# A change to a kernel

A Trainium2 kernel in raw Bass. Each change is traced through the code before it is run; then its result is given, and at the end why.

## The inputs

From the reference program:

~~~python
D_MODEL = 2048
BATCH = 1
SEQ = 256
DEPTH = 1
N_HEADS = 16
QK_NOPE_DIM = 128
QK_ROPE_DIM = 64
V_HEAD_DIM = 128
Q_LORA_RANK = 768
KV_LORA_RANK = 512
CONV_CHANNELS = D_MODEL
CONV_WIDTH = 31
CONV_PAD = CONV_WIDTH // 2
D_FF = 5632
ROPE_THETA = 10000.0
NORM_EPS = 1e-6
Q_BLOCK = 128
POS_OFFSET_MAX = 1024
COLS_CONV = 2 * CONV_CHANNELS
COLS_QDOWN = Q_LORA_RANK
COLS_KVDOWN = KV_LORA_RANK
COLS_KROPE = QK_ROPE_DIM
COLS_GATE_CONV = D_MODEL
COLS_GATE_MLA = D_MODEL
IN_COLS = COLS_CONV + COLS_QDOWN + COLS_KVDOWN + COLS_KROPE + COLS_GATE_CONV + COLS_GATE_MLA
IN_SPLITS = list(np.cumsum([COLS_CONV, COLS_QDOWN, COLS_KVDOWN, COLS_KROPE, COLS_GATE_CONV]).tolist())
kernel_name = "hybrid_conformer_mla_gated_encoder"
~~~

The reference program's inputs, by name, type and shape:

~~~text
x: float32 [1, 256, 2048]
positions: int32 [1, 256]
ffn1_norm_g: float32 [1, 2048]
ffn1_w_gate: float32 [1, 2048, 5632]
ffn1_w_up: float32 [1, 2048, 5632]
ffn1_w_down: float32 [1, 5632, 2048]
mix_norm_g: float32 [1, 2048]
w_in: float32 [1, 2048, 9536]
conv_w_dw: float32 [1, 31, 2048]
conv_b_dw: float32 [1, 2048]
conv_ln_g: float32 [1, 2048]
conv_ln_b: float32 [1, 2048]
conv_w_pw_out: float32 [1, 2048, 2048]
mla_q_norm_g: float32 [1, 768]
mla_w_uq: float32 [1, 768, 3072]
mla_kv_norm_g: float32 [1, 512]
mla_w_ukv: float32 [1, 512, 4096]
mla_w_o: float32 [1, 2048, 2048]
w_out: float32 [1, 2048, 2048]
ffn2_norm_g: float32 [1, 2048]
ffn2_w_gate: float32 [1, 2048, 5632]
ffn2_w_up: float32 [1, 2048, 5632]
ffn2_w_down: float32 [1, 5632, 2048]
final_norm_g: float32 [2048]
~~~

## The kernel

This version passes the check below. Parts that the changes do not touch are left out, as marked.

~~~python
from contextlib import ExitStack
import numpy as np
import concourse.bass as bass
from concourse import mybir
F32 = mybir.dt.float32
F32R = mybir.dt.float32r
I32 = mybir.dt.int32
ALU = mybir.AluOpType
ACT = mybir.ActivationFunctionType
AX = mybir.AxisListType
P = 128
T = 256
D = 2048
KT = D // P
D_FF = 5632
FT = D_FF // P
N_HEADS = 16
PAIRS = N_HEADS // 2
ROPE = 64
KV_RANK = 512
Q_RANK = 768
KVT = KV_RANK // P
QT = Q_RANK // P
TAPS = 31
PAD = TAPS // 2
HEAD_DIM = P + ROPE
SOFTMAX_SCALE = float(HEAD_DIM) ** -0.5
EPS = 1e-6
WIDE = 512
DEEP = 2
SLOTS = 4
UNIT = WIDE * DEEP
AHEAD = SLOTS
HALVED = 3
ROUNDER = 1.5 * 2.0 ** 23
PI_BELOW = 3.1415925
TWO_PI_PARTS = (6.25, 17.0 / 512.0, -1.7821788787841797e-05, 3.968374073792802e-09)
class Group:
    def __init__(self, kind, stage, i, width, deep, u0):
        self.kind, self.stage, self.i, self.width, self.deep, self.u0 = kind, stage, i, width, deep, u0
        self.n = deep // DEEP
        self.last = u0 + self.n - 1
        self.pair = 0
        self.act_before = 0
        self.dve_before = 0
        self.turn = 0
        self.turns = 0
class Turn:
    def __init__(self, hi_before, lo_before, hi, lo):
        self.hi_before, self.lo_before, self.hi, self.lo = hi_before, lo_before, hi, lo
ON_ACT = ("gate", "glu_gate", "sig_conv", "sig_mla")
TURNS = {"up": (2, 1, 1), "resid": (2, 2, 2), "glu": (2, 1, 0), "kv": (2, 2, 2), "q1": (2, 2, 2),
         "qrope": (2, 1, 1), "merge": (2, 1, 1)}
TURN_AFTER = {"kv": 4, "q1": 5}
LATE_TURN_AFTER = 11
class Plan:
    def __init__(self):
        self.groups, self.turns, self.units = [], [], []
# ... lines 59 to 123 left out
    def more_turns(self, n, hi, lo):
        first = len(self.turns)
        for _ in range(n):
            self.turns.append(Turn(self.his, self.los, hi, lo))
            self.his += hi
            self.los += lo
        return first
    def stage(self, name):
        return [g for g in self.groups if g.stage == name]
    def at(self, name):
        return self.stage(name)[0].u0
def encoder(nc, streams, xt_in, x_in, pos_in, gains_in, final_in, taps_in, const_in, freq_in, out):
    plan = Plan()
    groups, turns, units = plan.groups, plan.turns, plan.units
    n_units = len(units)
    H0 = plan.heads
    M0 = plan.at("mla_out")
    with ExitStack() as ctx:
        def sb(name, shape, dt=F32, stack=ctx):
            return stack.enter_context(nc.sbuf_tensor(name, shape, dt))
        def sem(name):
            return ctx.enter_context(nc.semaphore(name))
# ... lines 146 to 162 left out
        taps = sb("taps", [P, KT, TAPS + 1])
# ... lines 164 to 190 left out
        active = prod[:, :, :].rearrange("p a (b t) -> p (a b) t", b=2)
        sb("before_hidden", [P, 256])
        outs = ExitStack()
        hidden = sb("hidden", [P, FT, 2, T], F32R, outs)
        final_gain = sb("final_gain", [P, D], F32, outs)
        outs.close()
        outs = ExitStack()
        x0_squares = sb("x0_squares", [P, 2, D], F32, outs)
        sb("before_xt", [P, FT * 2 * T - KT * T - 2 * D], F32, outs)
        xt = sb("xt", [P, KT, T], F32, outs)
        outs.close()
        padded = sb("padded", [P, KT, T + 2 * PAD])
        conv = padded[:, :, PAD:PAD + T]
        sb("before_attn", [P, 32])
        outs = ExitStack()
        attn = sb("attn", [P, KT, 2, T], F32R, outs)
        outs.close()
        outs = ExitStack()
        scratch = sb("scratch", [P, PAIRS, 4, T], F32, outs)
        outs.close()
        conv_acc = scratch[:, 4:8, 1, :]
        conv_prod = (scratch[:, 4:8, 2, :], scratch[:, 4:8, 3, :])
        merged = sb("merged", [P, KT, 2, T], F32R)
        sig_conv = sb("sig_conv", [P, 2, D])
        outs = ExitStack()
        cq_raw = sb("cq_raw", [P, 2, Q_RANK], F32, outs)
        kr = sb("kr", [P, 2, ROPE], F32, outs)
        kr_cos = sb("kr_cos", [P, 2, ROPE], F32, outs)
        kr_sin = sb("kr_sin", [P, 2, ROPE], F32, outs)
        k_rot = sb("k_rot", [P, 2, 2, ROPE], F32, outs)
        outs.close()
        sig_mla = sb("sig_mla", [P, 2, D])
        outs = ExitStack()
        ln_squares = sb("ln_squares", [P, KT, T], F32, outs)
        ln_mean = sb("ln_mean", [P, T], F32, outs)
        ln_var = sb("ln_var", [P, T], F32, outs)
        ln_root = sb("ln_root", [P, T], F32, outs)
        ln_rstd = sb("ln_rstd", [P, T], F32, outs)
        outs.close()
        c_kv = sb("c_kv", [P, KVT, 2, T], F32R)
        c_q = sb("c_q", [P, QT, 2, T], F32R)
        k_rope = sb("k_rope", [P, 2, 2, T], F32R)
        value = sb("value", [P, 2, 2, 2 * P], F32R)
        averager = sb("averager", [P, P])
        gain = {}
        at = 0
        for name, n in (("ffn1", KT), ("mix", KT), ("ffn2", KT), ("ln_g", KT), ("ln_b", KT), ("q", QT), ("kv", KVT)):
            gain[name] = gains[:, at:at + n, :]
            at += n
        bank = [ctx.enter_context(nc.psum_tensor(f"bank{n}", [P, WIDE], F32)) for n in range(6)]
        turned_bank = [ctx.enter_context(nc.psum_tensor(f"turned{n}", [P, WIDE], F32)) for n in range(2)]
# ... lines 242 to 251 left out
        small_loaded = sem("small_loaded")
# ... lines 253 to 258 left out
        turned = sem("turned")
        turn_hi = sem("turn_hi")
        turn_lo = sem("turn_lo")
        x0_squared = sem("x0_squared")
        squared = sem("squared")
        var_ready = sem("var_ready")
        root_ready = sem("root_ready")
        factor_ready = sem("factor_ready")
        stat_step = sem("stat_step")
        scaled = sem("scaled")
        table_input = sem("table_input")
        table_loaded = sem("table_loaded")
        xt_hi = sem("xt_hi")
        xt_lo = sem("xt_lo")
        pos_float = sem("pos_float")
        angle_step = sem("angle_step")
        angle_ready = sem("angle_ready")
        trig_ready = sem("trig_ready")
        cleared = sem("cleared")
        tap_made = sem("tap_made")
        tap_done = sem("tap_done")
        key_step = sem("key_step")
        query_step = sem("query_step")
        q_hi = sem("q_hi")
        k_hi = sem("k_hi")
        v_hi = sem("v_hi")
        q_copied = sem("q_copied")
        k_copied = sem("k_copied")
        v_copied = sem("v_copied")
        scores_ready = sem("scores_ready")
        max_step = sem("max_step")
        max_ready = sem("max_ready")
        exp_ready = sem("exp_ready")
        inv_ready = sem("inv_ready")
        probs_ready = sem("probs_ready")
        value_summed = sem("value_summed")
        head_hi = sem("head_hi")
        head_lo = sem("head_lo")
        channels_summed = sem("channels_summed")
        centered = sem("centered")
        ln_squared = sem("ln_squared")
        ln_rooted = sem("ln_rooted")
        ln_scaled = sem("ln_scaled")
# ... lines 302 to 310 left out
        def banks(g):
            return bank[2 * g.pair], bank[2 * g.pair + 1]
        def columns_of(g):
            return slice(WIDE * g.i, WIDE * (g.i + 1))
        def freed(g):
            return (by_act, g.act_before + 2) if g.kind in ON_ACT else (by_dve, g.dve_before + 2)
        def turn_freed(n):
            t = turns[n]
            return (turn_lo, t.lo_before + t.lo) if t.lo else (turn_hi, t.hi_before + t.hi)
        STAT = {"x0": 1, "mix": 2, "kv": 3, "q": 4, "ffn2": 5, "final": 6}
        SQUARED = {"mix": 8, "kv": 10, "q": 12, "ffn2": 20, "final": 28}
        NEXT_STAT = {"ffn1_down": "mix", "w_out": "ffn2", "ffn2_down": "final"}
        FACTOR_OF = {"ffn1_up": "x0", "conv_in": "mix", "ffn2_up": "ffn2"}
        NEXT_GAIN = {"ffn1_down": "mix", "w_out": "ffn2"}
        FACTOR = {"ffn1_down": 0.5, "w_out": 1.0, "ffn2_down": 0.5}
        KV_END, Q_END = plan.stage("latents")[0].last, plan.stage("latents")[2].last
        MIX_END = plan.stage("ffn1_down")[-1].last
        FFN2_END = plan.stage("w_out")[-1].last
        D1 = plan.at("ffn1_down")
        TAIL = n_units - SLOTS
        HALF = D // 2
        BY_DVE = 1216
        X0_AT, OPEN_AT = 12, 16
        LN_SUMS, LN_CENTER, LN_DEVIATE, LN_SQUARES = M0 + 9, M0 + 15, M0 + 16, M0 + 18
        LN_VAR, LN_FACTOR, LN_SCALE, LN_OPEN = M0 + 24, M0 + 25, M0 + 26, M0 + 27
        MEAN_AT, VAR_AT = M0 + 10, M0 + 20
        CONV0, QR0 = plan.at("conv_in") + 22, plan.at("q_rope")
        SPARE, GATES = plan.stage("latents")[1].u0 + 4, plan.at("conv_gate") + 12
        N_TAPS = 4 * TAPS
        def taps_due(u):
            n = int(0.85 * max(0, min(u, SPARE) - CONV0) + 0.5 * max(0, min(u, GATES) - SPARE)
                    + max(0, min(u, QR0) - GATES)) + int(0.65 * max(0, u - H0 - 4))
            open_groups = sum(u >= g.last + 7 for g in plan.stage("conv_in") if g.kind == "glu")
            return min(n, TAPS * open_groups, N_TAPS)
        def by_scalar(t):
            return t % 3 != 1
        def taps_made(n):
            return 4 * sum(by_scalar(m % TAPS) for m in range(n + 1))
        def taps_done(n):
            return sum(0 if m % TAPS == 0 else 1 if by_scalar(m % TAPS) else 4 for m in range(n + 1))
        CONV_DONE = taps_done(N_TAPS - 1)
        block = ctx.enter_context(nc.Block())
        @block.sync
        def _(sp):
            def load(u):
                stage, at, n = units[u]
                if u >= SLOTS:
                    sp.wait_ge(lo_ready, u + 1 - SLOTS)
                sp.dma_start(raw[:, u % SLOTS, 0:n], streams[stage][at, :, 0:n]).then_inc(raw_loaded[u % SLOTS], 16)
            def load_xt(u):
                k = slice(DEEP * u, DEEP * (u + 1))
                sp.dma_start(xt[:, k, :], xt_in[:, k, :]).then_inc(xt_loaded[u], 16)
            def load_half(u, r):
                stage, at, n = units[u]
                cols = slice(r * WIDE, (r + 1) * WIDE)
                sp.dma_start(raw[:, u, cols], streams[stage][at, :, cols]).then_inc((first_loaded, raw_loaded)[r][u], 16)
            load_half(0, 0)
            sp.dma_start(xt[:, 0, :], xt_in[:, 0, :]).then_inc(xt_first, 16)
            sp.dma_start(gains[:, :, :], gains_in).then_inc(gains_loaded, 16)
            load_half(0, 1)
            sp.dma_start(xt[:, 1, :], xt_in[:, 1, :]).then_inc(xt_loaded[0], 16)
            for u in range(1, KT // DEEP):
                if u < HALVED:
                    load_half(u, 0)
                    load_xt(u)
                    load_half(u, 1)
                else:
                    load_xt(u)
                    load(u)
            sp.dma_start(identity[:, :], const_in).then_inc(small_loaded, 16)
            sp.dma_start(taps[:, :, :], taps_in).then_inc(small_loaded, 16)
            sp.dma_start(freq[:, :, :], freq_in).then_inc(small_loaded, 16)
            sp.dma_start(pos_i[:, :], pos_in).then_inc(small_loaded, 16)
            for u in range(KT // DEEP, n_units):
                if u == plan.at("ffn2_up") + 8:
                    sp.wait_ge(unit_used, plan.at("ffn2_up"))
                    sp.dma_start(final_gain[:, :], final_in).then_inc(final_loaded, 16)
                load(u)
                if X0_AT - 4 <= u < X0_AT:
                    cols = slice(WIDE * (u - X0_AT + 4), WIDE * (u - X0_AT + 5))
                    sp.dma_start(x[:, :, cols], x_in[:, :, cols]).then_inc(x_loaded, 16)
            sp.wait_ge(out_by_dve, 1)
            sp.dma_start(out[:, 0, 0:HALF], x[:, 0, 0:HALF]).then_inc(stored, 16)
            sp.wait_ge(out_by_act, 1)
            sp.dma_start(out[:, 0, HALF:D], x[:, 0, HALF:D]).then_inc(stored, 16)
            for n in range(2):
                cols = slice(BY_DVE // 2 * n, BY_DVE // 2 * (n + 1))
                sp.wait_ge(out_by_dve, n + 2)
                sp.dma_start(out[:, 1, cols], x[:, 1, cols]).then_inc(stored, 16)
            sp.wait_ge(stored, 80)
        @block.scalar
        def _(act):
            def round_unit(u):
                n = units[u][2]
                j = u % SLOTS
                act.wait_ge(raw_loaded[j], 16 * (u // SLOTS + 1))
                if u >= SLOTS:
                    act.wait_ge(unit_used, u + 1 - SLOTS)
                act.activation(w_hi[:, j, 0:n], raw[:, j, 0:n], ACT.Copy).then_inc(hi_ready, 1)
            def take_root(name):
                act.wait_ge(var_ready, STAT[name])
                act.activation(root[:, :], var[:, :], ACT.Sqrt).then_inc(root_ready, 1)
            def raise_x(k):
                act.activation(h[:, k, 0, :], xt[:, k, :], ACT.Copy, scale=gain["ffn1"][:, k, :]).then_inc(xt_hi, 1)
# ... lines 415 to 429 left out
            def square(src, dst, acc, kept=1):
                if squares[0] > kept:
                    act.wait_ge(squared, squares[0] - kept)
                squares[0] += 1
                act.activation(dst, src, ACT.Square, accum_out=acc).then_inc(squared, 1)
# ... lines 435 to 469 left out
            def take_turns(n):
                g = groups[n]
                for b in range(g.turns):
                    t = turned_bank[(g.turn + b) % 2]
                    act.wait_ge(turned, g.turn + b + 1)
                    pair = t[:, :].rearrange("p (b t) -> p b t", b=2)
                    k = 2 * b + (0 if g.kind in ("kv", "q1") else 4 * g.i)
                    if g.kind in ("up", "merge", "qrope"):
                        dst = {"up": hidden, "merge": merged, "qrope": q_rope}[g.kind]
                        act.activation(dst[:, k:k + 2, 0, :], pair, ACT.Copy).then_inc(turn_hi, 1)
                    elif g.kind in ("resid", "kv", "q1"):
                        dst, col = {"kv": (c_kv, "kv"), "q1": (c_q, "q"), "resid": (h, NEXT_GAIN.get(g.stage))}[g.kind]
                        for r in range(2):
                            act.activation(dst[:, k + r, 0, :], pair[:, r, :], ACT.Copy,
                                           scale=gain[col][:, k + r, :]).then_inc(turn_hi, 1)
                    elif g.kind == "glu":
                        act.activation(conv[:, k:k + 2, :], pair, ACT.Copy).then_inc(turn_hi, 1)
            def take_late_turns():
                act.wait_ge(turned, plan.q_turn + 1)
                for r in range(2):
                    act.activation(c_q[:, 4 + r, 0, :], turned_bank[plan.q_turn % 2][:, r * T:(r + 1) * T], ACT.Copy,
                                   scale=gain["q"][:, 4 + r, :]).then_inc(turn_hi, 1)
                t = turned_bank[plan.k_turn % 2]
                act.wait_ge(turned, plan.k_turn + 1)
                act.wait_ge(cleared, 4)
                for j in range(2):
                    rows = slice(ROPE * j, ROPE * (j + 1))
                    act.activation(k_rope[rows, j, 0, :], t[rows, 0:T], ACT.Copy).then_inc(turn_hi, 1)
            def make_tap(n):
                i, t = n // TAPS, n % TAPS
                if not by_scalar(t):
                    return
                if t == 0:
                    g = plan.stage("conv_in")[2 * i + 1]
                    act.wait_ge(turn_hi, turns[g.turn + 1].hi_before + 1)
                    act.wait_ge(cleared, 4)
                    if n:
                        act.wait_ge(tap_done, taps_done(n - 1))
                    for r in range(4):
                        m = 4 * i + r
                        act.activation(conv_acc[:, r, :], padded[:, m, 0:T], ACT.Identity, scale=taps[:, m, 0:1],
                                       bias=taps[:, m, TAPS:TAPS + 1]).then_inc(tap_made, 1)
                    return
                made = taps_made(n) // 4 - 1 - (i + 1)
# ... lines 514 to 516 left out
                for r in range(4):
                    m = 4 * i + r
                    act.activation(conv_prod[made % 2][:, r, :], padded[:, m, t:t + T], ACT.Copy,
                                   scale=taps[:, m, t:t + 1]).then_inc(tap_made, 1)
            def attend_exp(p):
                for j in range(2):
                    act.wait_ge(max_ready, 2 * p + j + 1)
                    for q in range(2):
                        act.activation(probs[:, j, q * T:(q + 1) * T], scores[j][:, q * T:(q + 1) * T], ACT.Exp,
                                       bias=row_max[:, j, q:q + 1], scale=SOFTMAX_SCALE,
                                       accum_out=row_sum[:, j, q:q + 1]).then_inc(exp_ready, 1)
            def attend_scale(p):
                for j in range(2):
                    act.wait_ge(inv_ready, 2 * p + j + 1)
                    for q in range(2):
                        cols = slice(q * T, (q + 1) * T)
                        act.activation(probs[:, j, cols], probs[:, j, cols], ACT.Copy,
                                       scale=row_inv[:, j, q:q + 1]).then_inc(probs_ready, 1)
            def attend_turn(p):
                for j in range(2):
                    n = plan.probs_turn + 2 * p + j
                    act.wait_ge(turned, n + 1)
                    act.activation(probs_t[:, j, :], turned_bank[n % 2][:, :], ACT.Copy).then_inc(turn_hi, 1)
            def attend_out(p):
                act.wait_ge(value_summed, p + 1)
                if p == 4:
                    act.wait_ge(tap_done, CONV_DONE)
                for j in range(2):
                    act.activation(attn[:, 2 * p + j, 0, :], out_bank[:, j * T:(j + 1) * T], ACT.Copy).then_inc(head_hi, 1)
            def keep_queries(s):
                act.wait_ge(unit_used, H0 + 4 * s + 2)
                if s:
                    act.wait_ge(scores_ready, 2 * s)
                act.activation(q_nope[:, :, 0, :], q_bank[:, :].rearrange("p (j t) -> p j t", j=2), ACT.Copy).then_inc(q_hi, 1)
            def keep_keys(s):
                act.wait_ge(unit_used, H0 + 4 * s + 3)
                if s:
                    act.wait_ge(scores_ready, 2 * s)
                act.activation(k_nope[:, :, 0, :], k_bank[:, :].rearrange("p (j t) -> p j t", j=2), ACT.Copy).then_inc(k_hi, 1)
            def keep_values(s):
                act.wait_ge(unit_used, H0 + 4 * s + 4)
                if s > 1:
                    act.wait_ge(value_summed, s - 1)
                act.activation(value[:, s % 2, :, :].rearrange("p k d -> p (k d)"), v_bank[:, :], ACT.Copy).then_inc(v_hi, 1)
            def keep_mean():
                act.wait_ge(turned, plan.mean_turn + 1)
                act.activation(ln_mean[:, :], turned_bank[plan.mean_turn % 2][:, 0:T], ACT.Copy).then_inc(turn_hi, 1)
            def deviate(i):
                act.wait_ge(centered, i + 1)
                act.activation(ln_squares[:, 4 * i:4 * i + 4, :], conv[:, 4 * i:4 * i + 4, :],
                               ACT.Square).then_inc(ln_squared, 1)
            def ln_take_root():
                t = turns[plan.var_turn]
                act.wait_ge(turn_lo, t.lo_before + t.lo)
                act.activation(ln_root[:, :], ln_var[:, :], ACT.Sqrt).then_inc(ln_rooted, 1)
            def open_channels(n):
                act.wait_ge(ln_scaled, n // 2 + 1)
                if n > 1:
                    act.wait_ge(ln_lo, n - 1)
                for r in range(2):
                    k = 2 * n + r
                    act.activation(active[:, k % 4, :], conv[:, k, :], ACT.Silu, scale=gain["ln_g"][:, k, :],
                                   bias=gain["ln_b"][:, k, :]).then_inc(ln_opened, 1)
            act.wait_ge(table_input, 1)
            act.activation(table[:, :], total[:, :], ACT.Copy).then_inc(table_loaded, 1)
            for u in range(n_units):
# ... lines 583 to 637 left out
                if u == n_units - SLOTS:
                    act.wait_ge(table_loaded, 1)
                    act.wait_ge(small_loaded, 64)
                    act.activation(table[:, :], identity[:, 0:2], ACT.Sqrt).then_inc(table_loaded, 1)
            g = groups[-1]
# ... lines 643 to 654 left out
        def _(pe):
            def multiply(dst, fixed, moving, first, last):
                fixed_hi, fixed_lo = fixed
                moving_hi, moving_lo = moving
                pe.matmul(dst, fixed_hi, moving_hi, start=first, stop=False)
                pe.matmul(dst, fixed_hi, moving_lo, start=False, stop=False)
                return pe.matmul(dst, fixed_lo, moving_hi, start=False, stop=last)
            def turn(n, src, first_column):
                if n > 1:
                    pe.wait_ge(*turn_freed(n - 2))
                for r in range(2):
                    for tt in range(2):
                        c = first_column + r * P
                        last = pe.transpose(turned_bank[n % 2][:, r * T + tt * P:r * T + (tt + 1) * P],
                                            src[:, tt, c:c + P], identity[:, :])
                last.then_inc(turned, 1)
            def turn_group(n):
                g = groups[n]
                if n == 1:
                    pe.wait_ge(small_loaded, 64)
                if g.kind in ("up", "glu", "resid"):
                    pe.wait_ge(by_dve, g.dve_before + 2)
# ... lines 677 to 688 left out
            def late_turns():
                pe.wait_ge(scaled, 4)
                turn(plan.q_turn, cq_raw, 4 * P)
                n = plan.k_turn
                pe.wait_ge(*turn_freed(n - 2))
                pe.wait_ge(key_step, 7)
                for tt in range(2):
                    last = pe.transpose(turned_bank[n % 2][:, tt * P:(tt + 1) * P],
                                        k_rot[:, tt, :, :].rearrange("p d c -> p (d c)"), identity[:, :])
                last.then_inc(turned, 1)
            def low_turned(stage, kinds, k):
                g = [g for g in plan.stage(stage) if g.kind in kinds][k // 4]
                t = turns[g.turn + k % 4 // 2]
                return t.lo_before + t.lo
            STATIONARY = {"ffn1_up": h, "ffn1_down": hidden, "conv_in": h, "latents": h, "conv_gate": h,
# ... lines 704 to 754 left out
            def open_tile(u, r, k, dst, hi, lo):
                a, b = slice(0, P), slice(P, T)
                pe.wait_ge(*((first_hi, u + 1), (hi_ready, u + 1))[r])
                pe.wait_ge(xt_hi, k + 1)
                pe.matmul(dst[0][:, :], h[:, k, 0, a], hi, start=k == 0, stop=False)
                pe.matmul(dst[1][:, :], h[:, k, 0, b], hi, start=k == 0, stop=False)
                pe.wait_ge(*((first_lo, u + 1), (lo_ready, u + 1))[r])
                pe.matmul(dst[0][:, :], h[:, k, 0, a], lo, start=False, stop=False)
                pe.matmul(dst[1][:, :], h[:, k, 0, b], lo, start=False, stop=False)
                pe.wait_ge(xt_lo, k + 1)
                pe.matmul(dst[0][:, :], h[:, k, 1, a], hi, start=False, stop=False)
                return pe.matmul(dst[1][:, :], h[:, k, 1, b], hi, start=False, stop=False)
            def last_units():
                g = groups[-1]
                for tt in range(2):
                    tokens = slice(tt * P, (tt + 1) * P)
                    for u in range(TAIL, n_units):
                        if tt == 0:
                            pe.wait_ge(lo_ready, u + 1)
                        for r in range(DEEP):
                            k = DEEP * (u - g.u0) + r
                            cols = slice(r * WIDE, (r + 1) * WIDE)
                            last = multiply(banks(g)[tt][:, :], (hidden[:, k, 0, tokens], hidden[:, k, 1, tokens]),
                                            (w_hi[:, u % SLOTS, cols], w_lo[:, u % SLOTS, cols]), False, k == g.deep - 1)
                        if tt == 1:
                            last.then_inc(unit_used, 1)
                    if tt == 0:
                        last.then_inc(first_tile_done, 1)
            def attend_scores(p):
                pe.wait_ge(q_copied, p + 1)
                pe.wait_ge(k_copied, p + 1)
                g = plan.stage("q_rope")[p // 4]
                pe.wait_ge(turn_lo, turns[g.turn + p % 4 // 2].lo_before + 1)
                if p:
                    pe.wait_ge(exp_ready, 4 * p)
# ... lines 790 to 800 left out
            def attend_turn(p):
                for j in range(2):
                    n = plan.probs_turn + 2 * p + j
                    pe.wait_ge(*turn_freed(n - 2))
                    pe.wait_ge(probs_ready, 4 * p + 2 * j + 2)
                    for q in range(2):
                        for k in range(2):
                            last = pe.transpose(turned_bank[n % 2][:, k * T + q * P:k * T + (q + 1) * P],
                                                probs[:, j, q * T + k * P:q * T + (k + 1) * P], identity[:, :])
                    last.then_inc(turned, 1)
# ... lines 811 to 826 left out
            def block_of(u, k):
                cols = slice(k * P, (k + 1) * P)
                return w_hi[:, u % SLOTS, cols], w_lo[:, u % SLOTS, cols]
            def head_pair(s):
                u = H0 + 4 * s
                if s:
                    attend_scores(s - 1)
                pe.wait_ge(q_copied, s) if s else pe.wait_ge(*freed(groups[plan.first_mla - 2]))
                for j in range(2):
                    pe.wait_ge(lo_ready, u + j + 1)
# ... lines 837 to 844 left out
                pe.wait_ge(lo_ready, u + 3)
                pe.wait_ge(k_copied, s) if s else pe.wait_ge(*freed(groups[plan.first_mla - 2]))
                for j in range(2):
                    for k in range(KVT):
# ... lines 849 to 851 left out
                pe.wait_ge(lo_ready, u + 4)
                pe.wait_ge(v_copied, s) if s else pe.wait_ge(*freed(groups[plan.first_mla - 1]))
                slot = (u + 3) % SLOTS
                for tt in range(2):
# ... lines 856 to 863 left out
            def turn_after(u):
                if u in plan.turn_at:
                    turn_group(plan.turn_at[u])
            def average(t, summed):
                pe.wait_ge(cleared, 5)
                pe.wait_ge(channels_summed, summed)
                pe.wait_ge(*turn_freed(t - 2))
                pe.matmul(turned_bank[t % 2][:, 0:T], averager[:, :], row_sums[:, 0, :], start=True,
                          stop=True).then_inc(turned, 1)
            u = 0
            while u < TAIL:
                if H0 <= u < M0:
                    head_pair((u - H0) // 4)
                    u += 4
                    continue
                if u == M0:
                    attend_scores(PAIRS - 1)
                if u in plan.starts:
                    wait_banks(plan.starts[u])
                    g = groups[plan.starts[u]]
                wide_unit(u, g)
                turn_after(u)
                if u == Q_END + LATE_TURN_AFTER:
                    late_turns()
                if u == M0:
                    attend_values(PAIRS - 2)
                if u == M0 + 3:
                    attend_turn(PAIRS - 1)
                if u == M0 + 4:
                    attend_values(PAIRS - 1)
                if u == MEAN_AT:
                    average(plan.mean_turn, 5)
                if u == VAR_AT:
                    average(plan.var_turn, 10)
                u += 1
            last_units()
        @block.vector
        def _(dve):
            st = [0]
            def linked(ins):
                st[0] += 1
                ins.then_inc(stat_step, 1)
                dve.wait_ge(stat_step, st[0])
            def split_unit(u):
                n, j = units[u][2], u % SLOTS
                dve.wait_ge(hi_ready, u + 1)
                dve.tensor_tensor(w_lo[:, j, 0:n], raw[:, j, 0:n], w_hi[:, j, 0:n], ALU.subtract).then_inc(lo_ready, 1)
            def lower_x(k):
                dve.wait_ge(xt_hi, k + 1)
                dve.scalar_tensor_tensor(out=h[:, k, 1, :], in0=xt[:, k, :], scalar=gain["ffn1"][:, k, :],
                                         in1=h[:, k, 0, :], op0=ALU.mult, op1=ALU.subtract).then_inc(xt_lo, 1)
            def open_unit(u):
                dve.wait_ge(first_hi, u + 1)
                dve.tensor_tensor(w_lo[:, u, 0:WIDE], raw[:, u, 0:WIDE], w_hi[:, u, 0:WIDE], ALU.subtract).then_inc(first_lo, 1)
                lower_x(DEEP * u)
                dve.wait_ge(hi_ready, u + 1)
                dve.tensor_tensor(w_lo[:, u, WIDE:UNIT], raw[:, u, WIDE:UNIT], w_hi[:, u, WIDE:UNIT],
                                  ALU.subtract).then_inc(lo_ready, 1)
                lower_x(DEEP * u + 1)
            def variance(name, parts, dim):
                stat = STAT[name]
                if name == "x0":
                    dve.wait_ge(x0_squared, 2)
                else:
                    dve.wait_ge(squared, SQUARED[name])
                src = sums[:, stat, :, 0]
                if parts > 1:
                    linked(dve.tensor_reduce(total[:, :], sums[:, stat, :, 0:parts], AX.X, ALU.add))
                    src = total[:, :]
                dve.tensor_scalar(var[:, :], src, 1.0 / dim, EPS, ALU.mult, ALU.add).then_inc(var_ready, 1)
            def factor(name, dst):
                n = STAT[name]
                dve.wait_ge(var_ready, n)
                dve.wait_ge(root_ready, n)
                linked(dve.reciprocal(dst[:, :], root[:, :]))
                linked(dve.tensor_tensor(root[:, :], dst[:, :], dst[:, :], ALU.mult))
                linked(dve.tensor_tensor(root[:, :], root[:, :], var[:, :], ALU.mult))
                linked(dve.tensor_scalar(root[:, :], root[:, :], -0.5, 1.5, ALU.mult, ALU.add))
                dve.tensor_tensor(dst[:, :], dst[:, :], root[:, :], ALU.mult).then_inc(factor_ready, 1)
                dve.wait_ge(factor_ready, n)
            prod_turns = [0]
            def prod_free(g):
                if prod_turns[0]:
                    dve.wait_ge(turned, prod_turns[0])
                prod_turns[0] = g.turn + g.turns
# ... lines 949 to 996 left out
            def rotate_queries(g, b):
                def heads_of(ap):
                    return ap.rearrange("p (n c) -> p n c", c=ROPE)
                half = ROPE // 2
                prod_free(g)
                for tt in range(2):
# ... lines 1003 to 1006 left out
                    dve.tensor_tensor(sines[:, :, 0:half], src[:, :, half:ROPE],
                                      sin[:, None, 0:half].to_broadcast((P, 8, half)), ALU.mult).then_inc(query_step, 1)
                    dve.tensor_tensor(sines[:, :, half:ROPE], src[:, :, 0:half],
                                      sin[:, None, half:ROPE].to_broadcast((P, 8, half)), ALU.mult).then_inc(by_dve, 1)
                for tt in range(2):
                    dve.wait_ge(query_step, 6 * g.i + 4)
                    dve.wait_ge(by_dve, g.dve_before + tt + 1)
                    dve.tensor_tensor(prod[:, tt, :], prod[:, tt, :], opened[:, tt, :], ALU.add).then_inc(query_step, 1)
            def rotate_keys():
                half = ROPE // 2
                dve.wait_ge(trig_ready, 1)
                dve.wait_ge(key_step, 2)
                dve.tensor_tensor(kr_cos[:, :, :], kr[:, :, :], trig[:, :, 1, :], ALU.mult).then_inc(key_step, 1)
                dve.tensor_tensor(kr_sin[:, :, 0:half], kr[:, :, half:ROPE], trig[:, :, 0, 0:half],
                                  ALU.mult).then_inc(key_step, 1)
                dve.tensor_tensor(kr_sin[:, :, half:ROPE], kr[:, :, 0:half], trig[:, :, 0, half:ROPE],
                                  ALU.mult).then_inc(key_step, 1)
                dve.wait_ge(key_step, 5)
                for d in range(2):
                    dve.tensor_tensor(k_rot[:, :, d, :], kr_cos[:, :, :], kr_sin[:, :, :], ALU.add).then_inc(key_step, 1)
            def take_turns(n):
                g = groups[n]
                for b in range(g.turns):
# ... lines 1030 to 1034 left out
                    if g.kind in ("up", "merge", "qrope"):
                        dst = {"up": hidden, "merge": merged, "qrope": q_rope}[g.kind]
                        dve.wait_ge(turn_hi, t.hi_before + 1)
                        dve.tensor_tensor(dst[:, k:k + 2, 1, :], pair, dst[:, k:k + 2, 0, :],
                                          ALU.subtract).then_inc(turn_lo, 1)
                    else:
                        dst, col = {"kv": (c_kv, "kv"), "q1": (c_q, "q"), "resid": (h, NEXT_GAIN.get(g.stage))}[g.kind]
                        dve.wait_ge(turn_hi, t.hi_before + t.hi)
                        for r in range(2):
                            dve.scalar_tensor_tensor(out=dst[:, k + r, 1, :], in0=pair[:, r, :], scalar=gain[col][:, k + r, :],
                                                     in1=dst[:, k + r, 0, :], op0=ALU.mult,
                                                     op1=ALU.subtract).then_inc(turn_lo, 1)
            def take_late_turns():
                dve.wait_ge(turn_hi, turns[plan.q_turn].hi_before + 2)
                for r in range(2):
                    dve.scalar_tensor_tensor(out=c_q[:, 4 + r, 1, :], in0=turned_bank[plan.q_turn % 2][:, r * T:(r + 1) * T],
                                             scalar=gain["q"][:, 4 + r, :], in1=c_q[:, 4 + r, 0, :], op0=ALU.mult,
                                             op1=ALU.subtract).then_inc(turn_lo, 1)
                dve.wait_ge(turn_hi, turns[plan.k_turn].hi_before + 2)
                for j in range(2):
                    rows = slice(ROPE * j, ROPE * (j + 1))
                    dve.tensor_tensor(k_rope[rows, j, 1, :], turned_bank[plan.k_turn % 2][rows, 0:T], k_rope[rows, j, 0, :],
                                      ALU.subtract).then_inc(turn_lo, 1)
            def clear_once():
                dve.memset(padded[:, :, 0:PAD], 0.0).then_inc(cleared, 1)
                dve.memset(padded[:, :, PAD + T:T + 2 * PAD], 0.0).then_inc(cleared, 1)
                dve.memset(k_rope[ROPE:P, 0, :, :].bitcast(F32), 0.0).then_inc(cleared, 1)
                dve.memset(k_rope[0:ROPE, 1, :, :].bitcast(F32), 0.0).then_inc(cleared, 1)
                dve.memset(averager[:, :], 1.0 / D).then_inc(cleared, 1)
            def laps_of_angles():
                dve.wait_ge(small_loaded, 64)
                dve.wait_ge(turned, plan.stage("ffn1_up")[-1].turn + 2)
                dve.tensor_copy(pos_f[:, :], pos_i[:, :]).then_inc(pos_float, 1)
                dve.wait_ge(pos_float, 1)
# ... lines 1069 to 1077 left out
            def reduced_angles():
                src = angle
                for c in TWO_PI_PARTS:
                    linked(dve.scalar_tensor_tensor(out=trig[:, :, :, :], in0=laps[:, :, :, :], scalar=-c,
                                                    in1=src[:, :, :, :], op0=ALU.mult, op1=ALU.add))
                    src = trig
                linked(dve.tensor_scalar(trig[:, :, 1, :], trig[:, :, 1, :], 0.5 * np.pi, None, ALU.add))
                dve.tensor_scalar(trig[:, :, :, :], trig[:, :, :, :], -PI_BELOW, PI_BELOW, ALU.max,
                                  ALU.min).then_inc(angle_ready, 1)
            def take_tap(n):
                i, t = n // TAPS, n % TAPS
# ... lines 1089 to 1103 left out
            def attend_max(p):
                for j in range(2):
                    dve.wait_ge(scores_ready, 2 * p + j + 1)
                    dve.tensor_reduce(row_inv[:, j, :], scores[j][:, :].rearrange("p (q k) -> p q k", q=2), AX.X,
                                      ALU.max).then_inc(max_step, 1)
                    dve.wait_ge(max_step, 2 * p + j + 1)
                    dve.tensor_scalar(row_max[:, j, :], row_inv[:, j, :], -SOFTMAX_SCALE, None,
                                      ALU.mult).then_inc(max_ready, 1)
            def attend_inv(p):
                for j in range(2):
                    dve.wait_ge(exp_ready, 4 * p + 2 * j + 2)
                    dve.reciprocal(row_inv[:, j, :], row_sum[:, j, :]).then_inc(inv_ready, 1)
            def keep_queries(s):
                dve.wait_ge(q_hi, s + 1)
                dve.tensor_tensor(q_nope[:, :, 1, :], q_bank[:, :].rearrange("p (j t) -> p j t", j=2), q_nope[:, :, 0, :],
                                  ALU.subtract).then_inc(q_copied, 1)
            def keep_keys(s):
                dve.wait_ge(k_hi, s + 1)
                dve.tensor_tensor(k_nope[:, :, 1, :], k_bank[:, :].rearrange("p (j t) -> p j t", j=2), k_nope[:, :, 0, :],
                                  ALU.subtract).then_inc(k_copied, 1)
            def keep_values(s):
                dve.wait_ge(v_hi, s + 1)
                hi, lo = (v[:, s % 2, :, :].rearrange("p k d -> p (k d)") for v in (value, value_lo))
                dve.tensor_tensor(lo, v_bank[:, :], hi, ALU.subtract).then_inc(v_copied, 1)
            def attend_turn(p):
                for j in range(2):
                    n = plan.probs_turn + 2 * p + j
                    dve.wait_ge(turn_hi, turns[n].hi_before + 1)
                    dve.tensor_tensor(probs_lo[:, j, :], turned_bank[n % 2][:, :], probs_t[:, j, :],
                                      ALU.subtract).then_inc(turn_lo, 1)
            def split_heads(p):
                dve.wait_ge(head_hi, 2 * p + 2)
                for j in range(2):
                    dve.tensor_tensor(attn[:, 2 * p + j, 1, :], out_bank[:, j * T:(j + 1) * T], attn[:, 2 * p + j, 0, :],
                                      ALU.subtract).then_inc(head_lo, 1)
            adds = [0]
            def add_channels(a, b, dst):
                if adds[0]:
                    dve.wait_ge(channels_summed, adds[0])
                adds[0] += 1
                dve.tensor_tensor(dst, a, b, ALU.add).then_inc(channels_summed, 1)
            def sum_channels(src, i):
                if i == 0:
                    add_channels(src[:, 0:4, :], src[:, 4:8, :], row_sums)
                elif i < 3:
                    add_channels(row_sums, src[:, 4 * i + 4:4 * i + 8, :], row_sums)
                else:
                    add_channels(row_sums[:, 0:2, :], row_sums[:, 2:4, :], row_sums[:, 0:2, :])
                    add_channels(row_sums[:, 0, :], row_sums[:, 1, :], row_sums[:, 0, :])
            def center(i):
                part = conv[:, 4 * i:4 * i + 4, :]
                dve.tensor_tensor(part, part, ln_mean[:, None, :].to_broadcast((P, 4, T)), ALU.subtract).then_inc(centered, 1)
            def ln_variance():
                dve.wait_ge(turned, plan.var_turn + 1)
                dve.tensor_scalar(ln_var[:, :], turned_bank[plan.var_turn % 2][:, 0:T], EPS, None,
                                  ALU.add).then_inc(turn_lo, 1)
            def ln_factor():
                dve.wait_ge(ln_rooted, 1)
                linked(dve.reciprocal(ln_rstd[:, :], ln_root[:, :]))
                linked(dve.tensor_tensor(ln_root[:, :], ln_rstd[:, :], ln_rstd[:, :], ALU.mult))
                linked(dve.scalar_tensor_tensor(out=ln_root[:, :], in0=ln_root[:, :], scalar=-0.5, in1=ln_var[:, :],
                                                op0=ALU.mult, op1=ALU.mult))
                linked(dve.scalar_tensor_tensor(out=ln_rstd[:, :], in0=ln_root[:, :], scalar=1.5, in1=ln_rstd[:, :],
                                                op0=ALU.add, op1=ALU.mult))
            def scale_channels(i):
                part = conv[:, 4 * i:4 * i + 4, :]
                dve.tensor_tensor(part, part, ln_rstd[:, None, :].to_broadcast((P, 4, T)), ALU.mult).then_inc(ln_scaled, 1)
            def split_channels(n):
                dve.wait_ge(ln_opened, 2 * n + 2)
                two = active[:, 2 * (n % 2):2 * (n % 2) + 2, :]
                dve.tensor_scalar(h[:, 2 * n:2 * n + 2, 0, :], two, 1.0, None, ALU.mult).then_inc(ln_hi, 1)
                dve.wait_ge(ln_hi, n + 1)
                dve.tensor_tensor(h[:, 2 * n:2 * n + 2, 1, :], two, h[:, 2 * n:2 * n + 2, 0, :],
                                  ALU.subtract).then_inc(ln_lo, 1)
            dve.memset(total[:, :], 0.0).then_inc(table_input, 1)
            dve.wait_ge(gains_loaded, 16)
            for u in range(n_units):
# ... lines 1181 to 1218 left out
                if u == KV_END + AHEAD + 1:
                    for tt in range(2):
                        dve.tensor_scalar(prod[:, tt, :], prod[:, tt, :], rstd_kv[:, tt:tt + 1], None,
                                          ALU.mult).then_inc(scaled, 1)
                if u == Q_END + AHEAD:
                    rotate_keys()
                if u == Q_END + AHEAD + 1:
                    for tt in range(2):
                        dve.tensor_scalar(cq_raw[:, tt, :], cq_raw[:, tt, :], rstd_q[:, tt:tt + 1], None,
                                          ALU.mult).then_inc(scaled, 1)
                for n in range(taps_due(u - 1), taps_due(u)):
                    take_tap(n)
                if part == 0 and 1 <= s <= PAIRS:
                    attend_inv(s - 1)
                if (s == PAIRS + 1 and part == 0) or (2 <= s <= PAIRS and part == 1):
                    split_heads(s - 2)
                if part == 3 and 1 <= s <= PAIRS:
                    attend_turn(s - 1)
                if LN_SUMS <= u < LN_SUMS + 4:
                    if u == LN_SUMS:
                        dve.wait_ge(tap_done, CONV_DONE)
                        dve.wait_ge(head_hi, N_HEADS)
                    sum_channels(conv, u - LN_SUMS)
                if LN_CENTER <= u < LN_CENTER + 4:
                    if u == LN_CENTER:
                        dve.wait_ge(turn_hi, turns[plan.mean_turn].hi_before + 1)
                    center(u - LN_CENTER)
                if LN_SQUARES <= u < LN_SQUARES + 4:
                    dve.wait_ge(ln_squared, min(u - LN_SQUARES + 2, 4))
                    sum_channels(ln_squares, u - LN_SQUARES)
                if u == LN_VAR:
                    ln_variance()
                if u == LN_FACTOR:
                    ln_factor()
                    dve.wait_ge(centered, 4)
                if LN_SCALE <= u < LN_SCALE + 4:
                    scale_channels(u - LN_SCALE)
                if LN_OPEN <= u < LN_OPEN + 8:
                    split_channels(u - LN_OPEN)
                for g in plan.stage("ffn2_down")[:3]:
                    if u == g.last + 8:
                        dve.wait_ge(final_loaded, 16)
                        dve.wait_ge(squared, SQUARED["ffn2"] + 2 * (g.i + 1))
# ... lines 1262 to 1289 left out
def units_of(w):
    k, width = w.shape
    return w.reshape(k // (DEEP * P), DEEP, P, width).transpose(0, 2, 1, 3).reshape(-1, P, DEEP * width)
def column_groups(*weights):
    cuts = range(0, weights[0].shape[1], WIDE)
    return np.concatenate([units_of(w[:, c:c + WIDE]) for c in cuts for w in weights], 0)
def padded_to(units, n):
    out = np.zeros(units.shape[:2] + (n,), units.dtype)
    out[:, :, :units.shape[2]] = units
    return out
def head_units(w_uq, w_ukv):
    q = w_uq.reshape(QT, P, PAIRS, 2, HEAD_DIM)[..., :P]
    kv = w_ukv.reshape(KVT, P, PAIRS, 2, 2 * P)
    out = np.zeros((PAIRS, 4, P, 2 * KVT * P), w_uq.dtype)
    for j in range(2):
        out[:, j, :, :QT * P] = q[:, :, :, j, :].transpose(2, 1, 0, 3).reshape(PAIRS, P, QT * P)
    out[:, 2] = kv[..., :P].transpose(2, 1, 3, 0, 4).reshape(PAIRS, P, 2 * KVT * P)
    out[:, 3] = kv[..., P:].transpose(2, 1, 0, 3, 4).reshape(PAIRS, P, 2 * KVT * P)
    return out.reshape(-1, P, 2 * KVT * P)
def columns(v):
    return v.reshape(-1, P).T[:, :, None]
def kernel(**inputs):
# ... lines 1312 to 1324 left out
        "conv_in": column_groups(conv_g, conv_a),
# ... lines 1326 to 1345 left out
    arrays["final_in"] = np.tile(a["final_norm_g"].reshape(1, D), (P, 1))
# ... lines 1347 to 1353 left out
    arrays["freq_in"] = np.tile(rows[None], (P, 1, 1))
    nc = _bacc.Bacc("TRN2", target_bir_lowering=False, num_devices=1, dynamic_dma_scratch_size=1024)
    handles, feeds = {}, {}
    for name, array in arrays.items():
        array = np.ascontiguousarray(array)
        feeds[f"in_{name}"] = array
        handles[name] = nc.dram_tensor(f"in_{name}", array.shape, mybir.dt.from_np(array.dtype),
                                       kind="ExternalInput").ap()
    out = nc.dram_tensor("out", (P, 2, D), F32, kind="ExternalOutput").ap()
# ... lines 1363 to 1368 left out
~~~

## The check

Each version is built for the chip and then run in the instruction-level simulator with its race detector on. The run must end, and the outputs must be finite and agree with the reference within bounds. A version can fail by a data race, a semaphore race, a deadlock, NaN or inf, wrong values, a read of memory that it has not written, or a refusal by the build. The simulator fills memory that was never written with NaN and refuses most reads of bytes that still belong to an earlier tile. The race detector takes semaphore waits and drains, with what follows from them, as order. Queue order serves between TensorE's matmuls and transposes, except in the row-tile case below; on another engine it does not order a compute instruction's write after an earlier compute instruction's read, whatever the distance. It also counts as data races, when nothing orders them, two engines on one PSUM bank and 32-partition quadrant, reads included; two matmuls from different row tiles of one tiling mode into one bank and quadrant; and two Pool instructions in which different Q7 cores both read or both write the same 16 partitions, the cores being counted from each operand's start partition. A wait on an engine's compute instruction covers its earlier compute instructions. Most reads of SBUF or PSUM bytes last written under another tensor's name are refused, padding included.

## Change 1, to the kernel above

~~~diff
--- before.py
+++ after.py
@@ -209,6 +209,7 @@
         scratch = sb("scratch", [P, PAIRS, 4, T], F32, outs)
         outs.close()
         conv_acc = scratch[:, 4:8, 1, :]
+        pool_acc, pool_prod = scratch[:, 0:4, 0, :], scratch[:, 0:4, 1, :]
         conv_prod = (scratch[:, 4:8, 2, :], scratch[:, 4:8, 3, :])
         merged = sb("merged", [P, KT, 2, T], F32R)
         sig_conv = sb("sig_conv", [P, 2, D])
@@ -277,6 +278,7 @@
         cleared = sem("cleared")
         tap_made = sem("tap_made")
         tap_done = sem("tap_done")
+        pool_tap = sem("pool_tap")
         key_step = sem("key_step")
         query_step = sem("query_step")
         q_hi = sem("q_hi")
@@ -336,10 +338,11 @@
         MEAN_AT, VAR_AT = M0 + 10, M0 + 20
         CONV0, QR0 = plan.at("conv_in") + 22, plan.at("q_rope")
         SPARE, GATES = plan.stage("latents")[1].u0 + 4, plan.at("conv_gate") + 12
-        N_TAPS = 4 * TAPS
+        N_TAPS = 3 * TAPS
+        POOL_DONE = 2 * TAPS
         def taps_due(u):
-            n = int(0.85 * max(0, min(u, SPARE) - CONV0) + 0.5 * max(0, min(u, GATES) - SPARE)
-                    + max(0, min(u, QR0) - GATES)) + int(0.65 * max(0, u - H0 - 4))
+            n = int(0.72 * max(0, min(u, SPARE) - CONV0) + 0.4 * max(0, min(u, GATES) - SPARE)
+                    + 0.87 * max(0, min(u, QR0) - GATES))
             open_groups = sum(u >= g.last + 7 for g in plan.stage("conv_in") if g.kind == "glu")
             return min(n, TAPS * open_groups, N_TAPS)
         def by_scalar(t):
@@ -541,6 +544,8 @@
                 act.wait_ge(value_summed, p + 1)
                 if p == 4:
                     act.wait_ge(tap_done, CONV_DONE)
+                if p == 0:
+                    act.wait_ge(pool_tap, POOL_DONE)
                 for j in range(2):
                     act.activation(attn[:, 2 * p + j, 0, :], out_bank[:, j * T:(j + 1) * T], ACT.Copy).then_inc(head_hi, 1)
             def keep_queries(s):
@@ -897,6 +902,24 @@
                     average(plan.var_turn, 10)
                 u += 1
             last_units()
+        @block.gpsimd
+        def _(pool):
+            g = plan.stage("conv_in")[7]
+            pool.wait_ge(small_loaded, 64)
+            pool.wait_ge(cleared, 2)
+            pool.wait_ge(turn_hi, turns[g.turn + 1].hi_before + 1)
+            m = slice(12, 16)
+            at = (P, 4, T)
+            pool.tensor_tensor(pool_acc, padded[:, m, 0:T], taps[:, m, 0:1].to_broadcast(at), ALU.mult).then_inc(pool_tap, 1)
+            pool.wait_ge(pool_tap, 1)
+            pool.tensor_tensor(pool_acc, pool_acc, taps[:, m, TAPS:TAPS + 1].to_broadcast(at), ALU.add).then_inc(pool_tap, 1)
+            for t in range(1, TAPS):
+                pool.wait_ge(pool_tap, 2 * t)
+                pool.tensor_tensor(pool_prod, padded[:, m, t:t + T], taps[:, m, t:t + 1].to_broadcast(at),
+                                   ALU.mult).then_inc(pool_tap, 1)
+                pool.wait_ge(pool_tap, 2 * t + 1)
+                dst = conv[:, m, :] if t == TAPS - 1 else pool_acc
+                pool.tensor_tensor(dst, pool_acc, pool_prod, ALU.add).then_inc(pool_tap, 1)
         @block.vector
         def _(dve):
             st = [0]
@@ -1237,6 +1260,7 @@
                 if LN_SUMS <= u < LN_SUMS + 4:
                     if u == LN_SUMS:
                         dve.wait_ge(tap_done, CONV_DONE)
+                        dve.wait_ge(pool_tap, POOL_DONE)
                         dve.wait_ge(head_hi, N_HEADS)
                     sum_channels(conv, u - LN_SUMS)
                 if LN_CENTER <= u < LN_CENTER + 4:
~~~

### Trace

1. The diff, hunk by hunk.
- Hunk 1: new views `pool_acc = scratch[:, 0:4, 0, :]` and `pool_prod = scratch[:, 0:4, 1, :]`, each [128, 4, 256] fp32 in SBUF. No new allocation.
- Hunk 2: new semaphore `pool_tap`.
- Hunk 3: `N_TAPS` goes from 124 to 93, `POOL_DONE` = 62, new rates in `taps_due`, and the term after `H0` is dropped. `CONV_DONE` follows `N_TAPS`.
- Hunk 4: ScalarE `attend_out(0)` waits `pool_tap >= 62`.
- Hunk 5: new GpSimd block for channel tiles 12 to 15. It reads `padded` and `taps`, writes `pool_acc`, `pool_prod` and `conv[:, 12:16, :]`, waits on `small_loaded`, `cleared`, `turn_hi`, `pool_tap`.
- Hunk 6: VectorE waits `pool_tap >= 62` at `LN_SUMS`.

2. Legality of the Pool operands. All operands are SBUF fp32 and start at partition 0; none is in PSUM. Each access has at most three dimensions, and the broadcast of `taps[:, m, t:t + 1]` is a zero step in the last one. With equal start partitions, Q7 core k reads and writes partitions 16k to 16k+15 in every instruction, so no two cores meet on one group of 16 partitions. The Pool block issues no DMA.

3. `pool_tap` by hand. The first multiply gives 1; `wait_ge(pool_tap, 1)`; the bias add gives 2. Trip t=1: wait 2, product gives 3, wait 3, add gives 4. Trip t=15: wait 30, product 31, wait 31, add 32. Trip t=30: wait 60, product 61, wait 61, add 62. The total 2 + 2·30 = 62 equals `POOL_DONE`. Is `pool_prod` overwritten while the previous add still reads it? The wait on 2t is the completion of that add. Only Pool increments the semaphore and every increment is waited for before the next instruction, so each value has one source.

4. Indices and values. The last window is `padded[:, m, 30:286]`, and the row length is T + 2·PAD = 286. `taps[:, m, 31]` lies inside `TAPS + 1` = 32 columns. `make_tap` computes in·`taps[m, 0]` + `taps[m, 31]` at t=0 and `padded[m, t:t+T]`·`taps[m, t]` later; Pool does the same for m = 12..15, which was group i=3. The final add writes `conv[:, 12:16, :]`, columns 15 to 270 of `padded`. The last Pool read of those columns is the product at t=30, complete at 61, and `wait_ge(pool_tap, 61)` precedes the write.

5. Pool's entry waits. `small_loaded >= 64` is all four small DMAs, `taps` among them. `cleared >= 2` is the two padding memsets, the first two of `clear_once`, each incrementing on VectorE. Group index 7 = 2·3 + 1 is the glu group of i=3. With `TURNS["glu"] = (2, 1, 0)`, each turn adds one `turn_hi`: b=0 writes `conv[:, 12:14]`, b=1 writes `conv[:, 14:16]`. The value `turns[g.turn + 1].hi_before + 1` is reached by the b=1 copy, and a wait on a ScalarE instruction covers its earlier ones. All four tiles are written before the first multiply.

6. Aliasing of `scratch` with `attn`. Both are [P, 8192] words at one address, since `outs` is closed between them. `scratch[:, p, c, :]` starts at word p·1024 + c·256; `attn[:, k, h, :]` at k·512 + h·256. So `pool_acc[p]` overlays `attn[:, 2p, 0]` and `pool_prod[p]` overlays `attn[:, 2p, 1]`, p = 0..3. Can `attn` be written while Pool still uses the bytes? The high halves come from `attend_out(p)`; p=0 now waits for 62, and p = 1..3 follow that wait in ScalarE's stream. The low halves come from `split_heads(p)`, which waits `head_hi >= 2p + 2`, an increment made after ScalarE's wait. Both writers are ordered after the last Pool add. Each Pool view is written under the name `scratch` before it is read, and `attn` rewrites those words under its own name before use.

7. Earlier users of those bytes. The printed `scratch` views are `scratch[:, 4:8, 1..3]`, words from 4096 up, disjoint from Pool's words below 4096. `scratch[:, 0:4]` was free of printed accesses. Is `ln_squares` or `cq_raw` overlaid on it? They are allocated after `merged`, so they lie beyond it. Lines 164 to 190 precede the allocation of `scratch` and cannot take views of it; lines 242 to 251 are left out and are not guessed at.

8. Does `taps_due` still reach 93? It must, or `tap_done` never reaches `CONV_DONE` and `attend_out(4)` hangs. `CONV_DONE`: per group, t in 1..30 with t % 3 == 1 gives ten taps at 4 and twenty at 1, total 60, so 180 for three groups (240 before). Unit counts rest on `Plan.__init__`, which is left out. From the shapes: `conv_in` has 8 groups of 16/2 = 8 units, 64 units from C, and CONV0 = C+22. If latents follow as three groups of 8, SPARE = C+76, a span of 54. If `conv_gate` begins at C+88, GATES = C+100, a span of 24. The sum is then 0.72·54 + 0.4·24 + 0.87·Δ = 48.48 + 0.87·Δ, with Δ = QR0 − GATES. Two gate stages of 32 units give QR0 = C+152, Δ = 52, and 48.48 + 45.24 = 93.72, whose integer part is 93. Δ = 51 would give 92. The old formula on the same layout gives 45.9 + 12 + 52 = 109, with 15 taps left for the dropped term, which fits the passing code. The count is reached with a margin under one tap, on a layout that the printed lines support without proving.

9. Changed pacing of taps. `open_groups` still caps n at 31 per opened glu group, and the slower rates only move taps later relative to the group's `turn_hi`. ScalarE and VectorE share `taps_due`; ScalarE's call sites and the body of `take_tap` are left out. `make_tap` still waits `tap_done >= taps_done(n - 1)` before rewriting `conv_acc`. With n at most 92, i is at most 2, so neither engine touches tiles 12 to 15 as taps.

10. Deadlock through the new waits. Pool depends on SP loads, `clear_once` and the `conv_in` turns. `make_tap(0)` already needed `cleared >= 4` during `conv_in`, so these all precede the heads at `H0`, where ScalarE first waits on `pool_tap`. No cycle forms. VectorE's reads of `conv[:, 12:16]` in `sum_channels` and `center` follow its new wait for 62; ScalarE's `deviate` follows `centered`.

11. Shared port. The Trainium skill page "SBUF — State Buffer" states that VectorE and GpSimd hold the shared port pair exclusively per instruction, the later one blocking until the first ends. That slows the overlapped work and changes no data.

12. Weighing. No fault follows from the printed lines. The remaining risks are the tap count of step 8, which would end as a hang, and unseen uses of `scratch`. The riskiest new access is Pool's use of `scratch[:, 0:4, 0:2]` over `attn[:, 0:8]`, closed by `act.wait_ge(pool_tap, POOL_DONE)` in `attend_out(0)`. The version is expected to pass.

Verdict before the run: it passes the check (chance of passing: 80 in 100).

### Result

The version passed the check. It also gave the right result on a Trainium2 chip.

## Why change 1 passed

A near version was refused by the build:

~~~text
ValueError: I-17283: Engine Pool is invalid for TensorScalarPtr instruction. Must be DVE. A scalar_tensor_tensor runs only on the Vector engine (DVE), and the compiler refuses the program. Use nc.vector.scalar_tensor_tensor
  line 1387, in kernel: encoder(nc, {n: handles[n] for n in names}, handles["xt_in"], handles["x_in"], handles["pos_in"],
  line 904, in encoder: @block.gpsimd
  line 919, in _: pool.scalar_tensor_tensor(out=pool_acc[:, r, :], in0=padded[:, m, t:t + T], scalar=taps[:, m, t:t + 1],
~~~

From that version to this one:

~~~diff
--- before.py
+++ after.py
@@ -210,5 +210,5 @@
         outs.close()
         conv_acc = scratch[:, 4:8, 1, :]
-        pool_acc = scratch[:, 4:8, 0, :]
+        pool_acc, pool_prod = scratch[:, 0:4, 0, :], scratch[:, 0:4, 1, :]
         conv_prod = (scratch[:, 4:8, 2, :], scratch[:, 4:8, 3, :])
         merged = sb("merged", [P, KT, 2, T], F32R)
@@ -340,5 +340,5 @@
         SPARE, GATES = plan.stage("latents")[1].u0 + 4, plan.at("conv_gate") + 12
         N_TAPS = 3 * TAPS
-        POOL_DONE = 4 * TAPS + 1
+        POOL_DONE = 2 * TAPS
         def taps_due(u):
             n = int(0.72 * max(0, min(u, SPARE) - CONV0) + 0.4 * max(0, min(u, GATES) - SPARE)
@@ -545,4 +545,5 @@
                 if p == 4:
                     act.wait_ge(tap_done, CONV_DONE)
+                if p == 0:
                     act.wait_ge(pool_tap, POOL_DONE)
                 for j in range(2):
@@ -908,17 +909,16 @@
             pool.wait_ge(cleared, 2)
             pool.wait_ge(turn_hi, turns[g.turn + 1].hi_before + 1)
-            for t in range(TAPS):
-                if t:
-                    pool.wait_ge(pool_tap, 4 * t)
-                for r in range(4):
-                    m = 12 + r
-                    if t == 0:
-                        pool.tensor_scalar(pool_acc[:, r, :], padded[:, m, 0:T], taps[:, m, 0:1], taps[:, m, TAPS:TAPS + 1],
-                                           ALU.mult, ALU.add).then_inc(pool_tap, 1)
-                    else:
-                        pool.scalar_tensor_tensor(out=pool_acc[:, r, :], in0=padded[:, m, t:t + T], scalar=taps[:, m, t:t + 1],
-                                                  in1=pool_acc[:, r, :], op0=ALU.mult, op1=ALU.add).then_inc(pool_tap, 1)
-            pool.wait_ge(pool_tap, 4 * TAPS)
-            pool.tensor_copy(conv[:, 12:16, :], pool_acc).then_inc(pool_tap, 1)
+            m = slice(12, 16)
+            at = (P, 4, T)
+            pool.tensor_tensor(pool_acc, padded[:, m, 0:T], taps[:, m, 0:1].to_broadcast(at), ALU.mult).then_inc(pool_tap, 1)
+            pool.wait_ge(pool_tap, 1)
+            pool.tensor_tensor(pool_acc, pool_acc, taps[:, m, TAPS:TAPS + 1].to_broadcast(at), ALU.add).then_inc(pool_tap, 1)
+            for t in range(1, TAPS):
+                pool.wait_ge(pool_tap, 2 * t)
+                pool.tensor_tensor(pool_prod, padded[:, m, t:t + T], taps[:, m, t:t + 1].to_broadcast(at),
+                                   ALU.mult).then_inc(pool_tap, 1)
+                pool.wait_ge(pool_tap, 2 * t + 1)
+                dst = conv[:, m, :] if t == TAPS - 1 else pool_acc
+                pool.tensor_tensor(dst, pool_acc, pool_prod, ALU.add).then_inc(pool_tap, 1)
         @block.vector
         def _(dve):
~~~

The change could most easily have broken on the choice of instruction for GpSimd. The near version fused each tap after the first into `pool.scalar_tensor_tensor(...)`, and the build refused it: "Engine Pool is invalid for TensorScalarPtr instruction. Must be DVE." That rule comes from the message. This version uses only `pool.tensor_tensor`, with the tap broadcast by `to_broadcast(at)`. The Trainium skill page "GPSIMD Engine Reference" describes that instruction running on the Q7 cores.

The split into multiply and add needs `pool_prod`, and this version puts a wait before every later instruction. The count is 2 + 2·30 = 62 = `POOL_DONE`.

The buffers also moved from `scratch[:, 4:8, 0, :]` to `scratch[:, 0:4, 0:2]`. A closed `outs` frees its address, so these words overlay both halves of `attn` tiles 0, 2, 4 and 6. The Pool wait therefore moved to `if p == 0: act.wait_ge(pool_tap, POOL_DONE)`. `split_heads` follows it through `head_hi`. Left at `p == 4`, `attend_out(0)` would have no wait on Pool's accumulator (not run).

By the same layout the words likely lie inside `hidden`: `padded` and `before_attn` fill 4576 + 32 = 4608 words, so they fall on tiles 9, 11, 13 and 15. Pool's `turn_hi` wait follows ScalarE's `turned` wait on transposes that come after the `ffn1_down` matmuls, which orders Pool's first write.

The trace in hindsight. Steps 3 and 6 decided it: the count of 62 and the `attend_out(0)` wait over the `attn` overlay.

Two risks were left unchecked. Step 2 tested operands only and did not ask whether `tensor_tensor` is allowed on Pool, the point on which the near version was refused. Step 7 named no earlier owner of the bytes. By the closed-`outs` rule of step 6, `hidden` and later `merged` likely share them.

Step 8 rested on a guessed layout from the left-out `Plan.__init__`. Its sums hold (93.72, and 180 for `CONV_DONE`), and the run ending settles that `taps_due` reaches 93. Step 9 rested on the left-out body of `take_tap` and on ScalarE's call sites.

To carry over. When VectorE work moves to GpSimd, check each instruction for that engine as well as its operands: `scalar_tensor_tensor` is refused on Pool, while the fp32 `tensor_tensor` used here, `ALU.mult` with a broadcast operand and `ALU.add`, is accepted. When the extra scratch view lies over an aliased tensor, check that the first writer of those words under the other name waits for Pool's final count.
